# A change to a kernel

A Trainium2 kernel in raw Bass for eight cores. Each change is traced through the code before it is run; then its result is given, and at the end why.

## The inputs

From the reference program:

~~~python
D_MODEL = 1024
BATCH = 1
SEQ = 1024
DEPTH = 1
DN_HEADS = 8
DN_HEAD_DIM = 128
DN_WIDTH = DN_HEADS * DN_HEAD_DIM
DN_CONV = 4
DN_CHUNK = 64
SB_HEADS = 8
SB_HEAD_DIM = 128
SB_WIDTH = SB_HEADS * SB_HEAD_DIM
SB_BLOCK = 128
D_FF = 2816
FFN_CONV = 3
EPS = 1e-6
DN_QKV_END = 3 * DN_WIDTH
DN_A_END = DN_QKV_END + DN_HEADS
DN_B_END = DN_A_END + DN_HEADS
DN_G_END = DN_B_END + DN_WIDTH
SB_QKV_END = DN_G_END + 3 * SB_WIDTH
IN_WIDTH = SB_QKV_END + 2 * D_MODEL
SPLIT_IDX = (DN_QKV_END, DN_A_END, DN_B_END, DN_G_END, SB_QKV_END)
kernel_name = 'hybrid_gdn_stickbreak_convffn'
_drawn_inputs = setup_inputs
def setup_inputs(seed: int = 0) -> dict:
    key = jax.random.key(seed)
    ks = jax.random.split(key, 20)
    L = DEPTH
    nrm = lambda k, shape, fan_in: jax.random.normal(k, shape, jnp.float32) * (fan_in ** -0.5)
    gain = lambda k, shape: 1.0 + 0.02 * jax.random.normal(k, shape, jnp.float32)
    x = jax.random.normal(ks[0], (BATCH, SEQ, D_MODEL), jnp.float32)
    norm1_w = gain(ks[1], (L, D_MODEL))
    w_in = nrm(ks[2], (L, D_MODEL, IN_WIDTH), D_MODEL)
    dn_conv_w = nrm(ks[3], (L, DN_CONV, 3 * DN_WIDTH), DN_CONV)
    dn_A_log = jnp.log(jax.random.uniform(ks[4], (L, DN_HEADS), jnp.float32, 1.0, 16.0))
    dt = jnp.exp(jax.random.uniform(ks[5], (L, DN_HEADS), jnp.float32, np.log(1e-3), np.log(1e-1)))
    dn_dt_bias = dt + jnp.log(-jnp.expm1(-dt))
    dn_norm_w = gain(ks[6], (L, DN_HEAD_DIM))
    w_proj_dn = nrm(ks[7], (L, DN_WIDTH, D_MODEL), DN_WIDTH)
    w_proj_sb = nrm(ks[8], (L, SB_WIDTH, D_MODEL), SB_WIDTH)
    w_out = nrm(ks[9], (L, D_MODEL, D_MODEL), D_MODEL)
    norm2_w = gain(ks[10], (L, D_MODEL))
    ffn_w_up = nrm(ks[11], (L, D_MODEL, 2 * D_FF), D_MODEL)
    ffn_conv_w = nrm(ks[12], (L, FFN_CONV, 2 * D_FF), FFN_CONV)
    ffn_w_down = nrm(ks[13], (L, D_FF, D_MODEL), D_FF)
    norm_f_w = gain(ks[14], (D_MODEL,))
    return {'x': x, 'norm1_w': norm1_w, 'w_in': w_in, 'dn_conv_w': dn_conv_w,
            'dn_A_log': dn_A_log, 'dn_dt_bias': dn_dt_bias, 'dn_norm_w': dn_norm_w,
            'w_proj_dn': w_proj_dn, 'w_proj_sb': w_proj_sb, 'w_out': w_out,
            'norm2_w': norm2_w, 'ffn_w_up': ffn_w_up, 'ffn_conv_w': ffn_conv_w,
            'ffn_w_down': ffn_w_down, 'norm_f_w': norm_f_w}
def setup_inputs(seed=0):
    import zlib
    import numpy as np
    out = dict(_drawn_inputs(seed))
    spreads = {}
    factors = {'norm1_w': 3.724, 'dn_norm_w': 8.0, 'norm2_w': 12.62, 'norm_f_w': 8.264}
    for name, (base, spread) in spreads.items():
        noise = np.random.default_rng([zlib.crc32(name.encode()), seed]).standard_normal(out[name].shape)
        drawn = base * np.exp(spread * noise) if base else spread * noise
        out[name] = __import__('jax').numpy.asarray(drawn.astype(out[name].dtype))
    for name, factor in factors.items():
        out[name] = (out[name] * factor).astype(out[name].dtype)
    return out
~~~

## The kernel

This version passes the check below. Parts that the changes do not touch are left out, as marked.

~~~python
from contextlib import ExitStack
import numpy as np
import concourse.bass as bass
from concourse import mybir
P = 128
CORES = 8
F32 = mybir.dt.float32
F32R = mybir.dt.float32r
BF16 = mybir.dt.bfloat16
ALU = mybir.AluOpType
ACT = mybir.ActivationFunctionType
EPS = 1e-6
BIG = 1e30
HEADS = 8
HALF = 512
BASE = 8
FIRST_LEVEL, LEVELS = 3, 7
# ... lines 18 to 20 left out
OWN = P + HALO
QOWN = OWN + DN_TAPS - 1
O0 = P - HALO
def numbered(names):
    return {name: i + 1 for i, name in enumerate(names)}
# ... lines 26 to 31 left out
DN_V, DN_K, SB_V, SB_K = range(4)
DN_Q, DN_G, SB_Q = range(3)
BIG_UNITS, OWN_UNITS = 4, 3
OWN_RING = 3
def projection_parts():
# ... lines 37 to 39 left out
    return frame(SB_K) + frame(DN_V)[:8] + own + frame(DN_V)[8:] + frame(DN_K) + frame(SB_V)
# ... lines 41 to 43 left out
                 1, 1, 1, 1, 1, 1, 1, 1, 1, 1, 1, 1, 1, 1, 1, 1, 1, 1, 1, 1, 1, 1, 1, 1, 1, 0]
PART_SLOT = [t for t, parts in enumerate(PARTS_IN_SLOT) for _ in range(parts)]
# ... lines 46 to 52 stand in the diff
    return OWN_SLOT if h else FIRST_OWN_SLOT
def delta_steps():
    pe = ["k0", "k1", "q", "gk0", "gk1", "gq", "v0", "v1", "kk0", "kk1", "qk"]
    act = ["sqk", "lnk", "sqq", "lnq", "rk", "ck", "kd0", "kd1", "eg", "eD", "eT", "vb0", "vb1"]
    dve = ["gk", "gc", "gq", "nb", "D0", "D1", "T", "L0", "L1", "at", "cq", "turned", "blocks", "U"]
    pool = [f"C{level}" for level in range(FIRST_LEVEL, LEVELS)]
    for j in range(BASE - 1, 0, -1):
        dve += [f"row{j}", f"part{j}"] * (j < BASE - 1) + [f"base{j}"]
    dve += ["y"]
    for level in range(FIRST_LEVEL, LEVELS):
        pe += [f"P{level}", f"X{level}", f"Y{level}"]
# ... lines 64 to 71 stand in the diff
    dve += ["no", "fo"]
    return numbered(pe), numbered(act), numbered(dve), numbered(pool)
D_PE, D_ACT, D_DVE, D_POOL = delta_steps()
SCANS = 4
A_PE = numbered(["v0", "v1", "z", "hz", "t1", "t0", "tot", "ht", "o"])
A_ACT = numbered(["v0", "v1", "keep1", "keep0", "beta1", "beta0", "hkeep", "hbeta", "t1", "quads", "t0", "o"])
# ... lines 78 to 87 stand in the diff
def silu_step(h, name):
    return step(h, SILUS if h else FIRST_SILUS, name)
def conv_step(h, name):
    return step(h, CONVS if h else FIRST_CONVS, name)
def build(nc, x_t, norm1, w_frame, w_own, w_ab, conv, a_log, dt_bias, dn_norm, w_tail, norm2,
          ffn_conv, norm_f, out):
    KB, T = x_t.shape[1], x_t.shape[2]
    D = KB * P
    TB = T // P
    FB = ffn_conv.shape[1] // 2
# ... lines 98 to 100 left out
    GATES = 2 * KB
    FIRST_GATE = OWN_UNITS * HEADS
    TAIL_UNITS = 2 * w_tail.shape[0]
    RING = 4
    DOWN_RING = 3
    DOWN_LAG = 2
    whole = ExitStack()
    with whole:
        def sem(name):
            return whole.enter_context(nc.semaphore(name))
        def sb(name, shape, dt=F32, ctx=whole):
            return ctx.enter_context(nc.sbuf_tensor(name, shape, dt))
        identf, ones = sb("identf", [P, P]), sb("ones", [P, P])
        identb = sb("identb", [P, P], BF16)
        eps, eps_q = sb("eps", [P, 1]), sb("eps_q", [P, 1])
        n1_own = sb("n1_own", [P, KB, QOWN])
# ... lines 117 to 125 left out
        X, Y, Y2, C0, C1, dec, vb, kd = xs
        Cs, Ys = [C0, C1], [Y, Y2]
        R = sb("R", [P, T // 2])
# ... lines 129 to 134 left out
        keep, beta = C1, X
        aT = sb("aT", [P, TB, OWN])
        hkeep, hbeta = C0[:, 0:SLICE + 1], Y2[:, 0:SLICE]
        nq, eg = sb("nq", [P, 2 * P]), sb("eg", [P, 2 * P])
# ... lines 139 to 142 left out
        S, rr, vnew = sb("S", [P, P]), sb("rr", [P, P]), sb("vnew", [P, P])
# ... lines 144 to 147 left out
        G, BETA, NBEG, EGL, EGLAST = range(5)
        tab = sb("tab", [P, HEADS, 5, TB])
# ... lines 150 to 159 left out
        psum = whole.enter_context(nc.psum_tensor("psum", [P, 8, HALF], F32))
# ... lines 161 to 165 left out
        dbank = [psum[:, 6, :], psum[:, 7, :]]
# ... lines 167 to 180 left out
        gemm_halves, gemm_read = sem("gemm_halves"), sem("gemm_read")
# ... lines 182 to 187 left out
        delta_vec, delta_pool = sem("delta_vec"), sem("delta_pool")
# ... lines 189 to 191 left out
        def chunk(n):
            return slice(n * P, (n + 1) * P)
        def halves(i):
            return slice(i * HALF, (i + 1) * HALF)
# ... lines 196 to 211 left out
        def load_own(sp, O):
            if O >= OWN_RING:
                sp.wait_ge(own_done, O - OWN_RING + 1)
            sp.dma_start(wo[O % OWN_RING][:, :, :], w_own[O]).then_inc(own_landed[O % OWN_RING], 16)
# ... lines 216 to 226 left out
        def splits_at(h, t):
            made = []
            for u in range(BIG_UNITS):
                if head_of(h, u) is None:
                    continue
                U = unit(head_of(h, u), u) + 2
# ... lines 233 to 239 left out
        def own_products(pe, O, width, act_rows, ks=range(8)):
            if ks[0] == 0:
                pe.wait_ge(own_landed[O % OWN_RING], 16 * (O // OWN_RING + 1))
                if O > OWN_UNITS * HEADS:
                    pe.wait_ge(own_read, O - 1)
                elif O >= OWN_UNITS:
                    pe.wait_ge(own_read, O - 2)
                elif O < 2:
                    pe.wait_ge(x_rstd, O + 1)
                else:
                    pe.wait_ge(gemm_read, frames_read(DN_K, 0))
            for k in ks:
                mm = pe.matmul(own_bank(O, width), wo[O % OWN_RING][:, k, :], act_rows[:, k, QOWN - width:QOWN],
                               start=(k == 0), stop=(k == KB - 1))
            if ks[-1] == KB - 1:
                mm.then_inc(own_done, 1)
# ... lines 256 to 274 left out
        def pe_project(pe, h, t, n1_hi, n1_lo):
# ... lines 276 to 280 left out
            for (u, half, k), slot in zip(PARTS, PART_SLOT):
                if slot != t or half is None or head_of(h, u) is None:
                    continue
                U = unit(head_of(h, u), u)
                frame_half(pe, U, half, k)
                frame_part(pe, U, half, k, n1_hi, n1_lo)
        CONVOLVED = {DN_V: (nv, "v", 2), DN_K: (nk, "k", 1)}
        def conv_sig(act, h, u, half):
            y, name, _ = CONVOLVED[u]
            act.wait_ge(conv_taps[half], conv_step(h, f"{name}3"))
            if silus_before(h, name, half):
                act.wait_ge(silus, silus_before(h, name, half))
            act.activation(sig[:, halves(half)], y[:, halves(half)], ACT.Sigmoid).then_inc(sigmoids, 1)
# ... lines 294 to 325 left out
        def evict(v, head, u, half):
            U = unit(head, u)
# ... lines 328 to 346 left out
        def own_evict(v, h, u):
            O = own_unit(h, u)
# ... lines 349 to 385 left out
        def conv_silu(pool, h, u, half):
            y, name, _ = CONVOLVED[u]
            pool.wait_ge(sigmoids, silu_step(h, f"{name}{half}"))
            pool.tensor_tensor(y[:, halves(half)], y[:, halves(half)], sig[:, halves(half)],
                               ALU.mult).then_inc(silus, 1)
        def q_silu(pool, h):
            pool.wait_ge(sigmoids, silu_step(h, "q"))
            pool.tensor_tensor(nq[:, O0:2 * P], nq[:, O0:2 * P], sig_o[:, :], ALU.mult).then_inc(silus, 1)
        def g_silu(pool, h):
            pool.wait_ge(sigmoids, silu_step(h, "g"))
            pool.tensor_tensor(ng[h % 2][:, :], ng[h % 2][:, :], sig_o[:, :], ALU.mult).then_inc(silus, 1)
# ... lines 397 to 425 left out
        def pe_delta(pe, h, t):
# ... lines 427 to 461 left out
            if t == 7:
                for i in (0, 1):
                    pe.wait_ge(delta_vec, step(h, D_DVE, f"D{i}"))
                    for q in range(4):
                        mm = pe.matmul(z_pair[i][:, chunk(q)], ck[:, chunk(4 * i + q)], ck[:, chunk(4 * i + q)],
                                       start=True, stop=True)
                    mm.then_inc(delta_products, 1)
            if t == 8:
                for n, cols in OWN_COLS.items():
                    mm = pe.matmul(dbank[0][:, 2 * P + cols.start:2 * P + cols.stop], ck[:, chunk(n)], nq[:, cols],
                                   start=True, stop=True)
                mm.then_inc(delta_products, 1)
            level, part = level_at(t)
            if part == 0:
# ... lines 476 to 479 left out
                else:
                    pe.wait_ge(delta_vec, step(h, D_DVE, "at"))
                    pe.wait_ge(delta_act, step(h, D_ACT, "eg"))
                y = Ys[(level - 1) % 2]
                for n in range(TB):
                    rows_, q = placed(n)
                    mm = pe.matmul(dbank[0][rows_, first(q)], Cs[level % 2][:, first(n)], y[:, second(n)], start=True, stop=True)
                mm.then_inc(delta_products, 1)
                for q in range(TB // 2):
                    tr = pe.transpose(dbank[1][:, chunk(q)], y[:, chunk(q)], identf[:, :])
                tr.then_inc(delta_products, 1)
            if part == 1:
                pe.wait_ge(delta_act, step(h, D_ACT, f"P{level}"))
                pe.wait_ge(delta_vec, step(h, D_DVE, f"X{level}"))
                for q in range(TB // 2):
# ... lines 495 to 509 stand in the diff
                if n in OWN_COLS:
                    cols = OWN_COLS[n]
                    pe.matmul(dbank[0][:, cols], S[:, :], cq[:, cols], start=True, stop=False)
                    mm = pe.matmul(dbank[0][:, cols], vnew[:, :], decT[:, cols], start=False, stop=True)
                if n < TB - 1:
                    mm = pe.matmul(dbank[1][:, chunk(2)], kd[:, chunk(n)], vnew[:, :], start=True, stop=True)
                mm.then_inc(delta_products, 1)
# ... lines 517 to 520 left out
        def act_delta(act, h, t):
            def out(dst, src, func=ACT.Copy, **kw):
                return act.activation(dst, src, func, **kw)
            def col(table, n):
                return tab[:, h, table, n:n + 1]
            if t == 0:
                act.wait_ge(delta_products, step(h, D_PE, "k1"))
                for n in range(TB):
                    last = out(X[:, chunk(n)], side_bank[n // 4][:, chunk(n % 4)], ACT.Square, accum_out=sums[:, 1, n:n + 1])
# ... lines 530 to 532 left out
            if t == 1:
                act.wait_ge(delta_products, step(h, D_PE, "q"))
                for n in (0, 1):
                    last = out(eg[:, chunk(n)], dbank[0][:, chunk(n)], ACT.Square, accum_out=sums[:, 0, n:n + 1])
# ... lines 537 to 541 left out
            if t == 3:
                out(ck[:, :], nk[:, :]).then_inc(delta_act, 1)
                act.wait_ge(delta_vec, step(h, D_DVE, "nb"))
                for i in (0, 1):
                    for q in range(4):
                        n = 4 * i + q
                        last = out(kd[:, chunk(n)], side_bank[i][:, chunk(q)], scale=col(EGL, n))
# ... lines 549 to 585 left out
        def vec_delta(v, h, t):
            def col(table, n):
                return tab[:, h, table, n:n + 1]
# ... lines 589 to 645 left out
            if t == 9:
                v.tensor_copy(inverse, base_diag[:, :])
                v.wait_ge(delta_vec, step(h, D_DVE, "L1"))
                for g in range(4):
                    quad = slice(32 * g, 32 * (g + 1))
                    last = v.transpose(quads[quad, :], dec[quad, :].rearrange("p (n g c) -> p n g c", n=TB, g=4)[:, :, g, :])
# ... lines 652 to 665 left out
            if t == 11:
# ... lines 667 to 669 left out
                for r in (0, 1):
                    last = v.tensor_tensor(
# ... lines 672 to 675 left out
                last.then_inc(delta_vec, 1)
            level, part = level_at(t)
            if part == 0:
                v.wait_ge(delta_products, step(h, D_PE, f"X{level}"))
                v.tensor_copy(X[:, 0:T // 2], dbank[1]).then_inc(delta_vec, 1)
            if part == 1:
                v.wait_ge(delta_products, step(h, D_PE, f"Y{level}"))
                change, there = to_next(dbank[1], level, 1, Ys[level % 2])
# ... lines 684 to 699 stand in the diff
                                       in1=ng[h % 2][:, :], op0=ALU.mult, op1=ALU.mult).then_inc(delta_vec, 1)
                v.wait_ge(delta_vec, step(h, D_DVE, "no"))
                v.wait_ge(delta_act, step(h, D_ACT, "ero"))
                v.tensor_tensor(o_dn[:, h, :], o_dn[:, h, :], orow[:, :], ALU.mult).then_inc(delta_vec, 1)
        def pool_delta(pool, h, t):
            slot = {3: 8, 4: LEVEL_SLOT, 5: LEVEL_SLOT + 1, 6: LEVEL_SLOT + 3}
            for level in [n for n in slot if slot[n] == t]:
                if level == 3:
                    pool.wait_ge(delta_vec, step(h, D_DVE, "L1"))
                elif level == 4:
                    pool.wait_ge(delta_vec, step(h, D_DVE, "y"))
# ... lines 711 to 793 left out
        def vec_attn(v, h, t):
            def scan(k, i, names):
                w = k.shape[-1] // SCANS
                first = (SCANS - 1 - i) * w
# ... lines 798 to 827 left out
        def pool_attn(pool, h, t):
            def shares(k, b, first, last):
                pool.tensor_tensor(b[:, first:last], b[:, first:last], k[:, first + 1:last + 1], ALU.mult).then_inc(attn_pool, 1)
            for r, done in ((1, SCANS // 2), (0, SCANS)):
                if t == Z_SLOT + done + 1 - r:
                    pool.wait_ge(attn_act, step(h, A_ACT, f"beta{r}"))
# ... lines 834 to 839 stand in the diff
        with frame_ctx:
            n1_hi = sb("n1_hi", [P, KB, T], F32R, frame_ctx)
# ... lines 842 to 847 left out
            AB = 2 * HEADS
            wab = ck[:, 0:KB * AB].rearrange("p (k n) -> p k n", k=KB)
            GROUP = 4
# ... lines 851 to 853 left out
            ea, n1w = ck[:, 528:536], ck[:, 536:544]
            y_ab, t1, t2, t3 = (nsk[:, 64 * i:64 * i + 64].rearrange("p (h n) -> p h n", h=HEADS) for i in range(4))
            gstep = nsk[:, 256:320]
            ab = nsk[:, 320:448].rearrange("p (c n) -> p c n", n=TB)
# ... lines 858 to 865 left out
            ab_sum, tab_act, tab_dve, pads = sem("ab_sum"), sem("tab_act"), sem("tab_dve"), sem("pads")
# ... lines 867 to 871 left out
            with nc.Block() as block:
                @block.sync
                def _(sp):
# ... lines 875 to 901 left out
                def _(pool):
# ... lines 903 to 954 left out
                    for q in (2, 3):
                        done(g.tensor_tensor(of_quad, of_quad, own_block[:, 4 * q:4 * q + 4], ALU.add))
                    done(g.tensor_copy(own_of_quad[:, :, 1:BASE], own_of_quad[:, :, 0:1].to_broadcast([P, 4, BASE - 1])))
                    done(g.tensor_tensor(base_diag[:, :], identf[:, 0:64], identf[:, 64:128], ALU.add))
                    for width in (32, 16, 8):
                        done(g.tensor_tensor(base_diag[:, 0:width], base_diag[:, 0:width], base_diag[:, width:2 * width], ALU.add))
                    done(g.tensor_copy(base_diag[:, BASE:TB * BASE].rearrange("p (n c) -> p n c", c=BASE),
                                       base_diag[:, 0:BASE].unsqueeze(1).to_broadcast([P, TB - 1, BASE])))
# ... lines 963 to 973 stand in the diff
                            pool_delta(pool, h, t)
                            pool_attn(pool, h, t)
# ... lines 976 to 980 left out
                def _(pe):
# ... lines 982 to 985 left out
                    def sum_squares(half, g):
                        pe.wait_ge(x_sum, sums_before(half, GROUP * (g + 1) - 1) + 1)
                        for n in range(4):
                            mm = pe.matmul(dbank[half][:, 2 * n:2 * n + 2], squares(half, GROUP * g)[:, chunk(n)], ones[:, 0:2],
                                           start=(g == 0 and n == 0), stop=(g == KB // GROUP - 1 and n == 3), skip_group_check=True)
                        mm.then_inc(x_ss, 1)
# ... lines 992 to 997 left out
                    def ab_products(half):
                        for i in range(KB // 4):
                            for c in range(4):
                                k = 4 * i + c
                                mm = pe.matmul(side_bank[half][2 * AB * c:2 * AB * (c + 1), :], wab_normed[:, k, :], xs[k][:, halves(half)],
# ... lines 1003 to 1030 left out
                    own_products(pe, own_unit(0, SB_Q), OWN, n1_own)
                    for half in (0, 1):
# ... lines 1033 to 1036 left out
                            pe.wait_ge(own_read, OWN_UNITS)
                        for k in range(KB):
# ... lines 1039 to 1050 stand in the diff
                    def high_part(half, k):
                        act.wait_ge(x_landed[KB * half + k], 16)
                        act.activation(n1_hi[:, k, halves(half)], xs[k][:, halves(half)], ACT.Copy,
                                       scale=n1w[:, k:k + 1]).then_inc(n_hi, 1)
                    def row_squares(half, k):
                        act.activation(squares(half, k), xs[k][:, halves(half)], ACT.Square).then_inc(x_sq, 1)
                    def roots(half):
                        act.wait_ge(x_ss, 2 * half + 2)
                        act.activation(std[:, 4 * half:4 * half + 4],
                                       dbank[half][:, 0:8].rearrange("p (n c) -> p n c", c=2)[:, :, 0], ACT.Sqrt,
                                       bias=eps[:, :], scale=1.0 / D).then_inc(x_std, 1)
                    def factor_rows(half):
                        act.wait_ge(x_rows, half + 1)
                        act.activation(rstd_rows[:, halves(half)], dbank[half], ACT.Copy).then_inc(x_rstd, 1)
# ... lines 1065 to 1081 left out
                    def softplus():
                        act.wait_ge(tab_dve, TAB_DVE["negabs"])
                        act.activation(t2, t1, ACT.Exp).then_inc(tab_act, 1)
                        act.activation(ea, al_b, ACT.Exp).then_inc(tab_act, 1)
                        act.wait_ge(tab_act, TAB_ACT["exp"])
                        act.activation(t3, t2, ACT.Ln, bias=ones[:, 0:1]).then_inc(tab_act, 1)
                    def decays():
                        act.wait_ge(tab_dve, TAB_DVE["left"])
                        act.activation(t2, tab[:, :, G, :], ACT.Exp).then_inc(tab_act, 1)
                        act.activation(tab[:, :, EGL, :], t1, ACT.Exp).then_inc(tab_act, 1)
# ... lines 1092 to 1106 stand in the diff
                    for h in range(HEADS):
                        for t in range(first_slots(h)):
# ... lines 1109 to 1115 left out
                def _(v):
# ... lines 1117 to 1189 left out
                    for j in range(1, DN_TAPS):
                        later_tap(v, 0, DN_V, 0, j)
# ... lines 1192 to 1196 left out
                    evict(v, 0, DN_V, 1)
                    for j in range(1, DN_TAPS):
# ... lines 1199 to 1205 stand in the diff
                    for h in range(HEADS):
                        for t in range(first_slots(h)):
# ... lines 1208 to 1211 left out
        with tail_ctx:
            ring = [sb(f"ring{i}", [P, 2, KB, P], F32, tail_ctx) for i in range(RING)]
            gates = sb("gates", [P, GATES, OWN], F32, tail_ctx)
            mix = sb("mix", [P, KB, OWN], F32, tail_ctx)
# ... lines 1216 to 1218 left out
            def carve(*shape):
                size = int(np.prod(shape))
                first, place[0] = place[0], place[0] + size
                view = flat[:, first:first + size]
                return view.rearrange("p (a b) -> p a b", a=shape[0]) if len(shape) == 2 else view
            n2 = carve(KB, OWN)
            sq2 = [carve(OWN), carve(OWN)]
            rstd2 = carve(OWN)
            a_ffn = [carve(P) for _ in range(DOWN_RING)]
# ... lines 1228 to 1241 stand in the diff
                return UP + 3 * f + s
            def down_unit(f):
# ... lines 1244 to 1246 left out
            small_in = sem("small_in")
            ring_landed = [sem(f"ring_landed{i}") for i in range(RING)]
            tail_units, tail_read = sem("tail_units"), sem("tail_read")
            mixed, scaled, sq_done, sq_summed = sem("mixed"), sem("scaled"), sem("sq_done"), sem("sq_summed")
# ... lines 1251 to 1263 stand in the diff
            def merge_part(t):
                i = t - MERGE_SLOT
                return (i // 2, i % 2) if 0 <= i < 2 * KB else (None, None)
            def landed(eng, r):
                pair = r // 2
                eng.wait_ge(ring_landed[pair % RING], 16 * (pair // RING + 1))
                return ring[pair % RING][:, r % 2, :, :]
            def tail_bank(q):
                return psum[:, q % 2, :]
            with nc.Block() as block:
                @block.sync
                def _(sp):
                    def load_ring(i):
                        for r in (2 * (i - RING), 2 * (i - RING) + 1) if i >= RING else ():
                            if is_down(r):
                                sp.wait_ge(down_hi, (r - UP) // 3 + 1)
                                sp.wait_ge(down_lo, (r - UP) // 3 + 1)
# ... lines 1281 to 1298 stand in the diff
                def _(pool):
                    for t in range(LAST_SLOTS, SLOTS):
                        pool_delta(pool, HEADS - 1, t)
                        pool_attn(pool, HEADS - 1, t)
                    for f in range(FB):
                        pool.wait_ge(down_hi, f + 1)
                        if f >= DOWN_RING:
                            pool.wait_ge(down_done, f - DOWN_RING + 1)
                        pool.tensor_tensor(d_lo[f % DOWN_RING][:, :, :], landed(pool, down_unit(f)), d_hi[f % DOWN_RING][:, :, :].bitcast(F32),
                                           ALU.subtract).then_inc(down_lo, 1)
                        pool.wait_ge(a_high, f + 1)
                        pool.tensor_tensor(a_lo[f % DOWN_RING][:, :], a_ffn[f % DOWN_RING], a_hi[f % DOWN_RING][:, :].bitcast(F32),
                                           ALU.subtract).then_inc(a_low, 1)
                @block.tensor
                def _(pe):
                    def tail_unit(q, src, ks=range(KB), r=None):
                        w = landed(pe, q if r is None else r)
                        if q >= 2 and ks[0] == 0:
                            pe.wait_ge(tail_read, q - 1)
                        for k in ks:
# ... lines 1319 to 1334 stand in the diff
                    for t in range(LAST_SLOTS, SLOTS):
                        h = HEADS - 1
# ... lines 1337 to 1344 stand in the diff
                            if (m, part) == (0, 0):
                                pe.wait_ge(attn_act, step(h, A_ACT, "o"))
                                pe.wait_ge(own_read, FIRST_GATE + GATES)
                            tail_unit(MERGE_B + m, o_sb, range(4 * part, 4 * part + 4))
                    for m in range((SLOTS - MERGE_SLOT) // 2, KB):
                        tail_unit(MERGE_B + m, o_sb)
# ... lines 1351 to 1375 stand in the diff
                        if i >= 2:
                            act.wait_ge(sq_summed, i - 1)
                        act.activation(sq2[i % 2][:, 0:width], src, ACT.Square).then_inc(sq_done, 1)
                    for t in range(LAST_SLOTS, SLOTS):
# ... lines 1380 to 1382 left out
                        for g in gates_read(t):
                            act.wait_ge(own_read, FIRST_GATE + g + 1)
                            act.activation(gates[:, g, :], gates[:, g, :], ACT.Sigmoid).then_inc(gates_done, 1)
                    for m in range(KB):
                        act.wait_ge(tail_read, OUT + m + 1)
                        square(m, x_own[:, m, :], OWN)
                    act.wait_ge(sq_summed, KB)
                    act.activation(rstd2, psum[:, 2, 0:OWN], ACT.Sqrt, bias=eps[:, :], scale=1.0 / D).then_inc(f_std, 1)
                    for f in range(FB):
                        if f >= DOWN_RING:
                            act.wait_ge(down_done, f - DOWN_RING + 1)
                        act.activation(d_hi[f % DOWN_RING][:, :, :], landed(act, down_unit(f)), ACT.Copy).then_inc(down_hi, 1)
                        act.wait_ge(f_conv, 6 * f + 3)
                        act.activation(cv[2 * (f % 2)], cv[2 * (f % 2)], ACT.Silu).then_inc(f_silu, 1)
# ... lines 1397 to 1406 stand in the diff
                        v.wait_ge(tail_units, q + 1)
                    def merge_b(m):
                        unit_done(MERGE_B + m)
                        v.wait_ge(gates_done, KB + m + 1)
                        v.tensor_tensor(mix[:, m, :], tail_bank(MERGE_B + m)[:, 0:OWN], gates[:, KB + m, :],
                                        ALU.mult).then_inc(tail_read, 1)
                    for t in range(LAST_SLOTS, SLOTS):
                        for g in gates_read(t):
                            v.wait_ge(own_done, FIRST_GATE + g + 1)
# ... lines 1416 to 1419 left out
                        m, part = merge_part(t - 1)
# ... lines 1421 to 1443 left out
                    for f in range(FB):
                        for s in (0, 1):
# ... lines 1446 to 1452 left out
                            for j in (1, 2):
                                v.wait_ge(f_conv, 6 * f + 3 * s + j)
                                v.scalar_tensor_tensor(out=cv[i], in0=upre[i][:, HALO - j:OWN - j], scalar=w[:, 2 - j:3 - j],
                                                       in1=cv[i], op0=ALU.mult, op1=ALU.add).then_inc(f_conv, 1)
                        v.wait_ge(f_conv, 6 * f + 6)
                        v.wait_ge(f_silu, f + 1)
# ... lines 1459 to 1470 stand in the diff
    a = {k: np.asarray(v) for k, v in inputs.items()}
    x = a["x"][0]
# ... lines 1473 to 1475 left out
    for core in range(CORES):
# ... lines 1477 to 1488 left out
    for core in range(CORES):
        y[0, core * P:(core + 1) * P] = np.asarray(results.results[core]["out"])
    return y
def layout(a):
# ... lines 1493 to 1495 left out
    def columns(v):
# ... lines 1497 to 1499 left out
    ab = dn + 2 * HEADS
# ... lines 1501 to 1527 left out
~~~

## The check

Each version is built for the chip and then run in the instruction-level simulator with its race detector on. The run must end, and the outputs must be finite and agree with the reference within bounds. A version can fail by a data race, a semaphore race, a deadlock, NaN or inf, wrong values, a read of memory that it has not written, or a refusal by the build. The simulator fills memory that was never written with NaN and refuses most reads of bytes that still belong to an earlier tile.

## Change 1, to the kernel above

~~~diff
--- before.py
+++ after.py
@@ -46,7 +46,8 @@
 HALF_DONE = {(u, half): t for (u, half, k), t in zip(PARTS, PART_SLOT) if k == 7}
 OWN_SLOT = 11
 CONV_START = {(u, half): HALF_DONE[u, half] + 1 for u in (DN_V, DN_K) for half in (0, 1)}
-CONV_START[DN_K, 0] += 3
+CONV_START[DN_K, 0] += 4
+CONV_START[DN_K, 1] += 2
 FIRST_OWN_SLOT = HALF_DONE[DN_K, 1] + 1
 Q_CONV = max(FIRST_OWN_SLOT + 1, CONV_START[DN_K, 1] + DN_TAPS)
 def own_slot(h):
@@ -64,8 +65,8 @@
         act += [f"P{level}", f"K{level}"]
         dve += [f"X{level}", f"Y{level}"]
     for n in range(8):
-        pe += [f"ks{n}", f"vn{n}", f"ds{n}"]
-        dve += ["s_init"] * (n == 0) + [f"r{n}"] + [f"s{n}"] * (n < 7)
+        pe += [f"ks{n}"] * (n > 0) + [f"vn{n}", f"ds{n}"]
+        dve += [f"r{n}"] * (n > 0) + [f"s{n}"] * (n < 7)
         act += [f"vn{n}"]
     pe += ["ss"]
     act += ["sqo", "lno", "ero"]
@@ -78,10 +79,10 @@
 A_DVE = numbered([f"scan{i}" for i in range(SCANS)] + ["hone", "hscan", "hlater", "hfactor", "ha", "ht"])
 A_POOL = numbered(["a1", "a0"])
 TAB_DVE = numbered(["wab", "ab", "y", "neg", "negabs", "softplus", "step", "G", "left", "nbeg"])
-TAB_ACT = numbered(["exp", "ea", "ln", "eg", "egl", "eglast", "beta"])
+TAB_ACT = numbered(["exp", "ea", "ln", "beta", "eg", "egl", "eglast"])
 SILUS = numbered(["v0", "v1", "k0", "k1", "q", "g"])
 CONVS = numbered([f"{name}{j}" for name in ("v", "k") for j in range(DN_TAPS)])
-FIRST_SILUS = numbered(["k0", "k1", "v0", "v1", "q", "g"])
+FIRST_SILUS = numbered(["k0", "k1", "v0", "q", "v1", "g"])
 FIRST_CONVS = numbered([f"{name}{j}" for name in ("k", "v") for j in range(DN_TAPS)])
 def step(h, table, name):
     return h * len(table) + table[name]
@@ -495,15 +496,17 @@
                     mm = pe.matmul(dbank[1][:, chunk(q)], X[:, chunk(q)], R[:, chunk(q)], start=True, stop=True)
                 mm.then_inc(delta_products, 1)
             n, part = chunk_at(t)
-            if part == 0:
-                pe.wait_ge(delta_vec, step(h, D_DVE, f"s{n - 1}" if n else "s_init"))
+            if part == 0 and n:
+                pe.wait_ge(delta_vec, step(h, D_DVE, f"s{n - 1}"))
                 pe.matmul(dbank[1][:, chunk(0)], ck[:, chunk(n)], S[:, :], start=True,
                           stop=True).then_inc(delta_products, 1)
             if part == 1:
-                pe.wait_ge(delta_vec, step(h, D_DVE, f"r{n}"))
                 if n == 0:
+                    pe.wait_ge(delta_vec, step(h, D_DVE, f"Y{LEVELS - 1}"))
                     pe.wait_ge(delta_act, step(h, D_ACT, f"K{LEVELS - 1}"))
-                pe.matmul(dbank[1][:, chunk(1)], Y[:, chunk(n)], rr[:, :], start=True,
+                else:
+                    pe.wait_ge(delta_vec, step(h, D_DVE, f"r{n}"))
+                pe.matmul(dbank[1][:, chunk(1)], Y[:, chunk(n)], rr[:, :] if n else vb[:, chunk(0)], start=True,
                           stop=True).then_inc(delta_products, 1)
             if part == 2:
                 pe.wait_ge(delta_act, step(h, D_ACT, f"vn{n}"))
@@ -684,16 +687,17 @@
                 old, _ = to_next(Ys[(level - 1) % 2][:, T // 2:T], level, 1, Ys[level % 2])
                 v.tensor_tensor(there, old, change, ALU.subtract).then_inc(delta_vec, 1)
             n, part = chunk_at(t)
-            if part == 0:
-                if n == 0:
-                    v.memset(S[:, :], 0.0).then_inc(delta_vec, 1)
+            if part == 0 and n:
                 v.wait_ge(delta_products, step(h, D_PE, f"ks{n}"))
                 v.scalar_tensor_tensor(out=rr[:, :], in0=dbank[1][:, chunk(0)], scalar=col(NBEG, n),
                                        in1=vb[:, chunk(n)], op0=ALU.mult, op1=ALU.add).then_inc(delta_vec, 1)
             if part == 2 and n < TB - 1:
                 v.wait_ge(delta_products, step(h, D_PE, f"ds{n}"))
-                v.scalar_tensor_tensor(out=S[:, :], in0=S[:, :], scalar=col(EGLAST, n),
-                                       in1=dbank[1][:, chunk(2)], op0=ALU.mult, op1=ALU.add).then_inc(delta_vec, 1)
+                if n == 0:
+                    v.tensor_copy(S[:, :], dbank[1][:, chunk(2)]).then_inc(delta_vec, 1)
+                else:
+                    v.scalar_tensor_tensor(out=S[:, :], in0=S[:, :], scalar=col(EGLAST, n),
+                                           in1=dbank[1][:, chunk(2)], op0=ALU.mult, op1=ALU.add).then_inc(delta_vec, 1)
             if t == NORM_SLOT + 1:
                 v.wait_ge(delta_act, step(h, D_ACT, "sqo"))
                 v.scalar_tensor_tensor(out=o_dn[:, h, :], in0=dbank[0][:, O0:2 * P], scalar=dnw[:, :],
@@ -834,6 +838,7 @@
                     pool.wait_ge(attn_vec, step(h, A_DVE, f"scan{done - 1}"))
                     shares(keep, beta, r * HALF, min((r + 1) * HALF, T - 1))
         LAST_SLOTS = HALF_DONE[SB_K, 1] + 1
+        FRAME_STEPS = KB // 2
         def first_slots(h):
             return LAST_SLOTS if h == HEADS - 1 else SLOTS
         frame_ctx = ExitStack()
@@ -963,11 +968,11 @@
                     for half in (0, 1):
                         conv_silu(pool, 0, DN_K, half)
                     split_lo(pool, 2)
-                    for half in (0, 1):
-                        conv_silu(pool, 0, DN_V, half)
+                    conv_silu(pool, 0, DN_V, 0)
+                    q_silu(pool, 0)
+                    conv_silu(pool, 0, DN_V, 1)
+                    g_silu(pool, 0)
                     split_lo(pool, 3)
-                    q_silu(pool, 0)
-                    g_silu(pool, 0)
                     split_lo(pool, 4)
                     for h in range(HEADS):
                         for t in range(first_slots(h)):
@@ -1039,12 +1044,14 @@
                             frame_half(pe, SB_V, half, k)
                             frame_part(pe, SB_V, half, k, n1_hi, n1_lo)
                     pe.wait_ge(tab_dve, TAB_DVE["nbeg"])
-                    pe.wait_ge(tab_act, TAB_ACT["beta"])
+                    pe.wait_ge(tab_act, TAB_ACT["eglast"])
                     for h in range(HEADS):
                         for t in range(first_slots(h)):
                             pe_attn(pe, h, t)
                             pe_delta(pe, h, t)
                             pe_project(pe, h + 1, t, n1_hi, n1_lo)
+                    pe.wait_ge(gemm_read, 2 * BIG_UNITS * HEADS - 1)
+                    own_products(pe, FIRST_GATE, OWN, n1_own, range(FRAME_STEPS))
                 @block.scalar
                 def _(act):
                     act.wait_ge(masks, 3)
@@ -1092,15 +1099,15 @@
                         act.activation(tab[:, :, EGLAST, :],
                                        sum_bank[:, 64:128].rearrange("p (h n) -> p h n", h=HEADS),
                                        ACT.Exp).then_inc(tab_act, 1)
-                        act.activation(tab[:, :, BETA, :], ab[:, HEADS:, :], ACT.Sigmoid).then_inc(tab_act, 1)
                     for half in (0, 1):
                         conv_sig(act, 0, DN_K, half)
                     split_hi(act, 2)
                     softplus()
                     split_hi(act, 3)
-                    for half in (0, 1):
-                        conv_sig(act, 0, DN_V, half)
+                    conv_sig(act, 0, DN_V, 0)
+                    act.activation(tab[:, :, BETA, :], ab[:, HEADS:, :], ACT.Sigmoid).then_inc(tab_act, 1)
                     q_sig(act, 0)
+                    conv_sig(act, 0, DN_V, 1)
                     g_sig(act, 0)
                     decays()
                     split_hi(act, 4)
@@ -1199,7 +1206,7 @@
                         later_tap(v, 0, DN_V, 1, j)
                     decay_sums()
                     evict(v, 0, SB_V, 0)
-                    v.wait_ge(tab_act, TAB_ACT["beta"])
+                    v.wait_ge(tab_act, TAB_ACT["eg"])
                     v.scalar_tensor_tensor(out=tab[:, :, NBEG, :], in0=tab[:, :, BETA, :], scalar=-1.0, in1=t2,
                                            op0=ALU.mult, op1=ALU.mult).then_inc(tab_dve, 1)
                     evict(v, 0, SB_V, 1)
@@ -1228,14 +1235,14 @@
             upre = [carve(OWN) for _ in range(4)]
             cv = [carve(P) for _ in range(4)]
             x2 = carve(D)
-            sumf, rstdf = carve(1), carve(1)
+            sumf, rstdf, biasf = carve(2), carve(1), carve(1)
+            x2_sq = n2[:, :, :].rearrange("p k c -> p (k c)")
             n2w = sb("n2w", [P, KB], F32, tail_ctx)
             nfw = sb("nfw", [P, D], F32, tail_ctx)
             a_hi = [sb(f"a_hi{i}", [P, P], F32R, tail_ctx) for i in range(DOWN_RING)]
             a_lo = [sb(f"a_lo{i}", [P, P], F32R, tail_ctx) for i in range(DOWN_RING)]
             d_hi = w_hi + [sb("d_hi2", [P, KB, P], F32R, tail_ctx)]
             d_lo = w_lo + [sb("d_lo2", [P, KB, P], F32R, tail_ctx)]
-            down_bank = psum[:, 6:8, :].rearrange("p b n -> p (b n)")
             taps = sb("taps", [P, 2 * FB, FFN_TAPS], F32, tail_ctx)
             MERGE_B, MERGE_A, OUT, UP = 0, KB, 2 * KB, 3 * KB
             def up_unit(f, s):
@@ -1251,13 +1258,15 @@
             f_std, f_rstd, f_conv, f_silu, f_prod = (sem(n) for n in ("f_std", "f_rstd", "f_conv", "f_silu", "f_prod"))
             down_hi, down_lo, a_high, a_low = sem("down_hi"), sem("down_lo"), sem("a_high"), sem("a_low")
             down_done, sum_done = sem("down_done"), sem("sum_done")
-            finals, stored = sem("finals"), sem("stored")
+            half_summed, weighted, f_bias = sem("half_summed"), sem("weighted"), sem("f_bias")
+            finals, stored = [sem("finals0"), sem("finals1")], sem("stored")
             MERGE_SLOT = HALO_SLOT + 15
+            RINGS_FROM = GATES - 2 * RING + 1
             def gate_steps(t):
                 steps, slots, early = GATES * KB, MERGE_SLOT - LEVEL_SLOT, 2 * KB * (LEVEL_SLOT - LAST_SLOTS)
                 first, last = (2 * KB * max(0, u - LAST_SLOTS) if u <= LEVEL_SLOT else
                                min(steps, early + (steps - early) * (u - LEVEL_SLOT) // slots) for u in (t, t + 1))
-                blocks_k = [divmod(i, KB) for i in range(first, last)]
+                blocks_k = [divmod(i, KB) for i in range(max(first, FRAME_STEPS), last)]
                 return [(g, [k for unit_, k in blocks_k if unit_ == g]) for g in sorted({g for g, k in blocks_k})]
             def gates_read(t):
                 return [g for g, ks in gate_steps(t - 1) if ks[-1] == KB - 1]
@@ -1281,18 +1290,17 @@
                             else:
                                 sp.wait_ge(tail_units, r + 1 if r < UP else r + 1 - (r - UP) // 3)
                         sp.dma_start(ring[i % RING][:, :, :, :], w_tail[i]).then_inc(ring_landed[i % RING], 16)
+                    for g in range(OWN_RING, GATES):
+                        load_own(sp, FIRST_GATE + g)
+                        if g >= RINGS_FROM and (g - RINGS_FROM) % 2 == 0:
+                            load_ring((g - RINGS_FROM) // 2)
                     sp.dma_start(n2w[:, :], norm2).then_inc(small_in, 16)
                     sp.dma_start(nfw[:, :], norm_f[0:1, :].to_broadcast([P, D])).then_inc(small_in, 16)
                     sp.dma_start(taps[:, :, :], ffn_conv).then_inc(small_in, 16)
-                    for g in range(OWN_RING, GATES):
-                        load_own(sp, FIRST_GATE + g)
-                        i = g - OWN_RING
-                        if i % 2 and i // 2 < RING:
-                            load_ring(i // 2)
                     for i in range(RING, TAIL_UNITS // 2):
                         load_ring(i)
                     for i in (0, 1):
-                        sp.wait_ge(finals, i + 1)
+                        sp.wait_ge(finals[i], 1)
                         sp.dma_start(out[:, halves(i)], x2[:, halves(i)]).then_inc(stored, 16)
                     sp.wait_ge(stored, 32)
                 @block.gpsimd
@@ -1319,16 +1327,27 @@
                             mm = pe.matmul(tail_bank(q)[:, 0:OWN], w[:, k, :], src[:, k, :], start=(k == 0), stop=(k == KB - 1))
                         if ks[-1] == KB - 1:
                             mm.then_inc(tail_units, 1)
+                    TERMS = ((a_hi, d_hi, a_high, down_hi), (a_hi, d_lo, a_high, down_lo), (a_lo, d_hi, a_low, down_hi))
+                    def down_half(f, j, i):
+                        a, w, _, _ = TERMS[j]
+                        columns = w[f % DOWN_RING][:, :, :].rearrange("p k n -> p (k n)")
+                        return pe.matmul(dbank[i], a[f % DOWN_RING][:, :], columns[:, halves(i)], start=(f == 0 and j == 0),
+                                         stop=(f == FB - 1 and j == len(TERMS) - 1))
                     def down(f):
-                        terms = ((a_hi, d_hi, a_high, down_hi), (a_hi, d_lo, a_high, down_lo), (a_lo, d_hi, a_low, down_hi))
-                        for j, (a, w, a_made, w_made) in enumerate(terms):
+                        for j, (_, _, a_made, w_made) in enumerate(TERMS):
                             pe.wait_ge(a_made, f + 1)
                             pe.wait_ge(w_made, f + 1)
-                            columns = w[f % DOWN_RING][:, :, :].rearrange("p k n -> p (k n)")
                             for i in (0, 1):
-                                mm = pe.matmul(dbank[i], a[f % DOWN_RING][:, :], columns[:, halves(i)], start=(f == 0 and j == 0),
-                                               stop=(f == FB - 1 and j == len(terms) - 1))
+                                mm = down_half(f, j, i)
                         mm.then_inc(down_done, 1)
+                    def last_down():
+                        for i in (0, 1):
+                            for j, (_, _, a_made, w_made) in enumerate(TERMS):
+                                if i == 0:
+                                    pe.wait_ge(a_made, FB)
+                                    pe.wait_ge(w_made, FB)
+                                mm = down_half(FB - 1, j, i)
+                            mm.then_inc(down_done if i else half_summed, 1)
                     def residual():
                         for m in range(KB):
                             pe.matmul(dbank[m // 4][:, chunk(m % 4)], x_own[:, m, HALO:OWN], identf[:, :], start=False, stop=False)
@@ -1337,8 +1356,8 @@
                         pe_attn(pe, h, t)
                         pe_delta(pe, h, t)
                         for g, ks in gate_steps(t):
-                            if g < 2 and ks[0] == 0:
-                                pe.wait_ge(gemm_read, 2 * BIG_UNITS * HEADS - 1 + g)
+                            if (g, ks[0]) == (1, 0):
+                                pe.wait_ge(gemm_read, 2 * BIG_UNITS * HEADS)
                             own_products(pe, FIRST_GATE + g, OWN, n1_own, ks)
                         m, part = merge_part(t)
                         if m is not None:
@@ -1351,25 +1370,29 @@
                     pe.wait_ge(delta_vec, step(HEADS - 1, D_DVE, "fo"))
                     for m in range(KB):
                         tail_unit(MERGE_A + m, o_dn)
-                    for m in range(KB):
-                        if m == 0:
-                            pe.wait_ge(mixed, KB)
-                        tail_unit(OUT + m, mix)
                     def sum_squares(i, width, bank):
                         pe.wait_ge(sq_done, i + 1)
                         pe.matmul(bank[:, 0:width], ones[:, :], sq2[i % 2][:, 0:width], start=(i % KB == 0),
                                   stop=(i % KB == KB - 1)).then_inc(sq_summed, 1)
-                    for i in range(KB):
-                        sum_squares(i, OWN, psum[:, 2, :])
+                    for k in range(KB):
+                        pe.wait_ge(mixed, k + 1)
+                        tail_unit(OUT, mix, [k])
+                    for m in range(1, KB):
+                        tail_unit(OUT + m, mix)
+                        if m >= 2:
+                            sum_squares(m - 2, OWN, psum[:, 2, :])
+                    sum_squares(KB - 2, OWN, psum[:, 2, :])
                     pe.wait_ge(scaled, KB)
                     for f in range(FB + DOWN_LAG):
                         if f < FB:
                             for s in (0, 1):
                                 tail_unit(UP + 2 * f + s, n2, r=up_unit(f, s))
-                        if f >= DOWN_LAG:
+                                if (f, s) == (0, 0):
+                                    sum_squares(KB - 1, OWN, psum[:, 2, :])
+                        if DOWN_LAG <= f < FB + DOWN_LAG - 1:
                             down(f - DOWN_LAG)
-                        if f == DOWN_LAG:
-                            residual()
+                    residual()
+                    last_down()
                 @block.scalar
                 def _(act):
                     def square(i, src, width):
@@ -1397,10 +1420,18 @@
                         act.wait_ge(f_prod, f + 1)
                         act.activation(a_hi[f % DOWN_RING][:, :], a_ffn[f % DOWN_RING], ACT.Copy).then_inc(a_high, 1)
                     act.activation(rstdf, eps[:, :], ACT.Sqrt)
-                    act.wait_ge(down_done, FB)
-                    act.activation(x2, down_bank, ACT.Square, accum_out=sumf).then_inc(sum_done, 1)
-                    act.wait_ge(sum_done, 1)
-                    act.activation(rstdf, sumf, ACT.Sqrt, bias=eps[:, :], scale=1.0 / D).then_inc(f_std, 1)
+                    for i in (0, 1):
+                        if i:
+                            act.wait_ge(down_done, FB)
+                        else:
+                            act.wait_ge(half_summed, 1)
+                        act.activation(x2_sq[:, halves(i)], dbank[i], ACT.Square, accum_out=sumf[:, i:i + 1]).then_inc(sum_done, 1)
+                    act.wait_ge(sum_done, 2)
+                    act.wait_ge(f_bias, 1)
+                    act.activation(rstdf, sumf[:, 1:2], ACT.Sqrt, bias=biasf, scale=1.0 / D).then_inc(f_std, 1)
+                    act.wait_ge(weighted, 2)
+                    act.wait_ge(f_rstd, 2)
+                    act.activation(x2[:, halves(1)], x2[:, halves(1)], ACT.Copy, scale=rstdf).then_inc(finals[1], 1)
                 @block.vector
                 def _(v):
                     def unit_done(q):
@@ -1459,12 +1490,19 @@
                         if f >= DOWN_RING:
                             v.wait_ge(a_low, f - DOWN_RING + 1)
                         v.tensor_tensor(a_ffn[f % DOWN_RING], cv[2 * (f % 2)], cv[2 * (f % 2) + 1], ALU.mult).then_inc(f_prod, 1)
+                    def weigh(i):
+                        v.tensor_tensor(x2[:, halves(i)], dbank[i], nfw[:, halves(i)], ALU.mult).then_inc(weighted, 1)
+                    v.wait_ge(half_summed, 1)
+                    weigh(0)
+                    v.wait_ge(sum_done, 1)
+                    v.tensor_scalar(biasf, sumf[:, 0:1], 1.0 / D, EPS, ALU.mult, ALU.add).then_inc(f_bias, 1)
+                    v.wait_ge(down_done, FB)
+                    weigh(1)
                     v.wait_ge(f_std, 2)
                     v.reciprocal(rstdf, rstdf).then_inc(f_rstd, 1)
+                    v.wait_ge(weighted, 1)
                     v.wait_ge(f_rstd, 2)
-                    for i in (0, 1):
-                        v.scalar_tensor_tensor(out=x2[:, halves(i)], in0=dbank[i], scalar=rstdf, in1=nfw[:, halves(i)],
-                                               op0=ALU.mult, op1=ALU.mult).then_inc(finals, 1)
+                    v.tensor_scalar(x2[:, halves(0)], x2[:, halves(0)], rstdf, None, ALU.mult).then_inc(finals[0], 1)
 def kernel(**inputs):
     import concourse.bacc as bacc
     from concourse.bass_utils import run_bass_kernel_spmd
~~~

### Trace

1. Hunks in order.
- Slot table: `CONV_START[DN_K, 0]` +4, `[DN_K, 1]` +2, and so `Q_CONV`.
- Step tables: `ks0`, `s_init`, `r0` removed; `TAB_ACT` and `FIRST_SILUS` reordered.
- PE and vector delta: chunk 0 uses `vb` instead of `rr`, and S is copied.
- `FRAME_STEPS` = 4: the first half of gate 0 moves into the frame block; `gate_steps` and its waits follow.
- Head 0 order on Pool and ACT; the `nbeg` and PE table waits.
- Carves: `sumf` is 2 wide, `biasf` and `x2_sq` are new, `down_bank` is removed.
- Semaphores: `half_summed`, `weighted`, `f_bias` and a `finals` pair.
- SP load order, `last_down`, per-k OUT unit 0, delayed square sums, and a final norm shared by ACT and DVE.

2. Conv slots. The K half 0 start moves one slot later and half 1 two later. `Q_CONV` follows half 1 through `CONV_START[DN_K, 1] + DN_TAPS`. `conv_sig` waits `conv_taps[half]`, one semaphore per half, so the halves cannot fill each other's count. The exact contents of `PARTS_IN_SLOT` and the dispatch are left out. The printed lines show no reordering of evictions against `gemm_read`.

3. Chunk 0 of delta. Old: S = 0, so r0 = NBEG·0 + vb0 = vb0. New: the product is `Y[:, chunk(0)]` with `vb[:, chunk(0)]`, the same value. Who orders vb? ACT step `K6` is waited and follows `vb0`, `vb1` in the act list. Y is written by DVE step `Y6`, also waited; that wait covers DVE's read of `dbank[1]` before PE writes chunk(1). Both inputs and the bank are covered.

4. S. For n=0, `tensor_copy(S, dbank[1] chunk 2)` waits `ds0`. EGLAST·0 + ds equals ds. The previous head's PE reads of S are earlier matmuls, which complete in order before `ds0`. For n=1, `ks1` waits `s0`, `r1` waits `ks1`, `vn1` waits `r1`, `ds1` follows, then DVE reads S, so the same-engine read is ordered through PE. For n=7 there is no `kd` product and no s7; `mm` must then come from `OWN_COLS`, so chunk 7 is in it. Would chunk 0 also be in it and read an unwritten S? The definition of `OWN_COLS` is left out. The halo is two columns just before the 128 own ones, and 7 is the last chunk, so 6 and 7 fit.

5. Counts. PE issues vn0, ds0, ks1, vn1, ds1, and so on; the list is the same. DVE issues Y6, s0, r1, s1; the same. WAR on vb for the next head: PE's vn0 read is followed by ACT's own `vn0` wait, so ACT's later write is behind it.

6. Head 0 tables. ACT issues exp, ea, ln, beta, eg, egl, eglast, which matches the new `TAB_ACT`. `nbeg` waits eg = 5, which covers beta = 4. PE waits eglast = 7. Beta reads `ab` after ACT has waited `negabs`, which comes after `ab` in `TAB_DVE`.

7. Silus. ACT sigmoids: k0, k1, v0, q, v1, g. Pool: k0, k1, v0, q, v1, g. Both match 1..6. `split_lo(pool, 3)` now follows g. Can g depend on unit 3? PE waits `own_read, OWN_UNITS` around the SB_V loop, so the own units are evicted from products that need no unit 3 weights. No cycle shows; the vector order at lines 1192 to 1196 is left out.

8. Gate 0 early. O=24 waits own_landed[0] ≥ 144, own_read ≥ 22 and gemm_read ≥ 63. Does the 63rd eviction fall in the frame block? SB_K half 0 is done before half 1, whose done slot is LAST_SLOTS−1, so its successor slot is inside. In the tail at t = LAST_SLOTS, steps 4..15 give g=0 ks 4..7 and g=1 ks 0..7. `start` is at k=0 only and own_done rises at k=7. g=1 waits 64. A single group remains split correctly.

9. SP. RINGS_FROM = 16−8+1 = 9; g = 9, 11, 13, 15 load rings 0..3, then rings from 4. The last own load waits own_done 38, made by gates 0..13, which need no ring. The small loads come later but their consumers use `small_in`. No cycle.

10. OUT unit 0. k=0 waits tail_read 15 and mixed 1; k=7 waits mixed 8. Unit 14's reader of bank 0 is finished, and unit 15 is in bank 1. `mixed` is per m only by a left-out line, although the old wait of KB agrees.

11. Square sums. m=2..7 issue sums 0..5, then sum 6. Then `pe.wait_ge(scaled, KB)` precedes sum 7, while ACT's rstd2 needs `sq_summed` 8. If `scaled` needed rstd2, this would be a deadlock. Its writers lie in the left-out vector lines. rstd2 is a per-column `[P, OWN]` row that can be applied when the up products are read, so n2 may be only x times norm2. No printed line closes this; it stays a risk.

12. Down. Loop f=2..22 runs down(0..20); `residual` follows with start False on groups already begun. `last_down` does j 0..2 on `dbank[0]`, increments `half_summed`, then does the same on `dbank[1]`, and `down_done` reaches 22. Stop falls at j=2. All waits of half 1 were met in half 0.

13. Final norm. sum0/D + EPS goes to `biasf` after sum_done 1. ACT takes sqrt(sum1/D + biasf) after sum_done 2 and f_bias 1. DVE inverts it after f_std 2; both scalings wait f_rstd 2 and their `weighted` count. `x2_sq` is 1040 columns over n2, wide enough for 1024, and its PE reads are finished before `half_summed`. Each output DMA waits its own `finals[i]`.

14. Bank sharing. ACT Square(0) and DVE `weigh(0)` both wait only `half_summed` 1 and read `dbank[0]`; the same holds for `dbank[1]` after `down_done`. The Trainium skill's PSUM page says that reads of one bank by two engines collide on silicon, even reads against reads. Both are pure reads here, so no value is disturbed in data order. Whether the race detector counts read against read is not settled by the printed code. This is a true hazard of the chip.

15. Weighing. Values and counts agree everywhere printed. Two doubts remain: the unordered paired reads of step 14, which would be a B, and the `scaled` wait of step 11, which would be a D. The riskiest new access checked is PE's read of `vb` chunk 0, closed by the `K{LEVELS - 1}` wait. The forecast is a pass, with the bank reads as the main reservation.

Verdict before the run: it passes the check (chance of passing: 64 in 100).

### Result

The version failed with a data race.

~~~text
PsumBankConflict: PSUM bank conflict (core 0): Activation READ(psum) and the earlier DVE READ(psum) both use PSUM bank 6, partitions 0-31, and nothing orders them: the earlier instruction is DVE instruction #1241 and engine Activation is only synchronized with DVE instructions through #1240.
Prior Instruction I-9908 : DVE TensorTensor wait:S[half_summed]>=1 out=[dt.float32@scratch_set+2846:[[8192, 128], [1, 512]]] in=[dt.float32@psum_set+3072:[[4096, 128], [1, 512]], dt.float32@nfw_set:[[1024, 128], [1, 512]]] op=AluOpType.mult  update:S[weighted]++1
Current Instruction I-9191 : ACT Activation wait:S[half_summed]>=1 out=[dt.float32@scratch_set:[[8192, 128], [1, 512]], dt.float32@scratch_set+3870:[[8192, 128], [1, 1]]] in=[dt.float32@psum_set+3072:[[4096, 128], [1, 512]], 0, 1, 0] func=ActivationFunctionType.Square  update:S[sum_done]++1
~~~

## Trying a fix

Step 14 found this pair: I-9191 is `Square` of `dbank[0]`, I-9908 is `weigh(0)`, both on bank 6 behind only `half_summed`; bank 7 repeats it behind `down_done`. Each `weigh(i)` must follow its square; `sum_done` already counts the squares, so waits on DVE suffice.

~~~diff
--- before.py
+++ after.py
@@ -1494,8 +1494,9 @@
                         v.tensor_tensor(x2[:, halves(i)], dbank[i], nfw[:, halves(i)], ALU.mult).then_inc(weighted, 1)
                     v.wait_ge(half_summed, 1)
-                    weigh(0)
                     v.wait_ge(sum_done, 1)
                     v.tensor_scalar(biasf, sumf[:, 0:1], 1.0 / D, EPS, ALU.mult, ALU.add).then_inc(f_bias, 1)
+                    weigh(0)
                     v.wait_ge(down_done, FB)
+                    v.wait_ge(sum_done, 2)
                     weigh(1)
                     v.wait_ge(f_std, 2)
~~~

`sum_done` 1 ends the square of bank 6 before `weigh(0)`, and `sum_done` 2 ends that of bank 7 before `weigh(1)`. No cycle arises: neither square waits for DVE, and `f_bias` is raised before DVE waits for 2. No count or space changes. The reported instructions lie behind the `scaled` wait, so the doubt of step 11 is likely gone. What remains is a value error or a later race that this one hid. Chance of passing: 90 in 100.

The patched version passed the check.

The pass confirms that `sum_done` 1 before `weigh(0)` and `sum_done` 2 before `weigh(1)` clear the report without a deadlock; the patched version was not run on a chip. The patch cures the fault, for both banks. It gives up only the overlap of each `Square` with the `weigh` of its half, which the banks do not allow. No run tested the wait for `sum_done` 2 alone, so it is not proven separately.

## Why change 1 failed

The skill's PSUM page decides the case: two engines may not access one bank and quadrant at once, two reads included. Before the change, DVE read `dbank[i]` only after `f_rstd` 2. That count follows `f_std` 2, behind ACT's `Square`. A chip could be harmed too: the page measures such reads as raising `PSUM_COLLISION` and mostly returning wrong data. This kernel on a chip: not run.

The trace in hindsight. Step 14 found the exact pair, bank and shared wait, then let it go: "Both are pure reads here, so no value is disturbed in data order". That is no defence on the chip, where colliding readers mostly get wrong data. Its other doubt, whether the race detector counts read against read, is true of the printed code, but the skill's page already gives such a pair as a collision, so the doubt should not have counted toward a pass. Step 15 then ranked a known unordered pair below a pass.

Step 14's second pair, on `dbank[1]` after `down_done`, is equally unordered in the failing version, though the message does not name it; the patched version orders both.

Step 11's possible deadlock did not materialise: the patched version keeps that PE order and ends. Step 12 says that `down_done` reaches 22: 21 calls of `down` plus one in `last_down`, which is right for FB = 2816/128. Step 9 has a wrong count: the last own load is unit 39, so it waits `own_done` 39 - 3 + 1 = 37, made by gates 0..12, not 38 and gates 0..13; its conclusion that no cycle arises still stands.

To carry over. When two engines access the same PSUM bank in the same 32-partition quadrant, look for a chain of waits or an all-engine barrier that orders the two accesses, and treat the absence of both as a bank conflict, even where both only read. A wait that both engines share, such as `half_summed` here, orders neither after the other.
